# A change to a kernel

A Trainium2 kernel in Tile. Each change is traced through the code before it is run; then its result is given, and at the end why.

## The inputs

From the reference program:

~~~python
D_MODEL = 1024
BATCH = 1
SEQ = 2048
DEPTH = 2
CTX_LEN = 256
GRID_W = 64
HG_HEADS = 4
HG_DK = 64
HG_DV = 64
HG_W = HG_HEADS * HG_DV
MLA_HEADS = 4
MLA_NOPE = 128
MLA_ROPE = 64
MLA_DV = 128
MLA_Q_RANK = 256
MLA_KV_RANK = 128
MLA_QK = MLA_NOPE + MLA_ROPE
MLA_W = MLA_HEADS * MLA_DV
MLA_SCALE = MLA_QK ** -0.5
GLA_HEADS = 4
GLA_DK = 32
GLA_DV = 64
GLA_GATE_RANK = 16
GLA_TAU = 16.0
GLA_W = GLA_HEADS * GLA_DV
MIX_W = HG_W + MLA_W + GLA_W
CHUNK = 64
Q_BLOCK = 128
ROPE_BASE = 10000.0
ROPE_FREQS = MLA_ROPE // 4
NORM_EPS = 1e-6
FORGET_MIN = 1e-6
DEEPNORM_ALPHA = (2 * DEPTH) ** 0.25
DEEPNORM_BETA = (8 * DEPTH) ** -0.25
IN_SPLITS = (HG_HEADS * HG_DK, HG_HEADS * HG_DK, HG_HEADS * HG_DK, HG_W, HG_W,
             MLA_Q_RANK, MLA_KV_RANK, MLA_ROPE, MLA_W,
             GLA_HEADS * GLA_DK, GLA_HEADS * GLA_DK, GLA_W, GLA_GATE_RANK, GLA_GATE_RANK, GLA_W)
IN_W = sum(IN_SPLITS)
kernel_name = "hymba_hgrn2_mla_gla_prefix_trunk"
F32 = jnp.float32
def setup_inputs(seed: int = 0) -> dict:
    key = jax.random.key(seed)
    ks = jax.random.split(key, 19)
    def nrm(k, shape, s):
        return jax.random.normal(k, shape, F32) * s
    D = D_MODEL
    return {
        "x": nrm(ks[0], (BATCH, SEQ, D), 1.0),
        "c": nrm(ks[1], (BATCH, D), 1.0),
        "ctx": nrm(ks[2], (BATCH, CTX_LEN, D), 1.0),
        "c_ctx": nrm(ks[3], (D,), 1.0),
        "w_mod": nrm(ks[4], (DEPTH, D, 3 * D), 0.5 * D ** -0.5),
        "b_mod": nrm(ks[5], (DEPTH, 3 * D), 0.02),
        "w_in": nrm(ks[6], (DEPTH, D, IN_W), D ** -0.5),
        "w_out": nrm(ks[7], (DEPTH, MIX_W, D), DEEPNORM_BETA * MIX_W ** -0.5),
        "ln_g": 1.0 + nrm(ks[8], (DEPTH, D), 0.02),
        "ln_b": nrm(ks[9], (DEPTH, D), 0.02),
        "hg_lb_logits": nrm(ks[10], (DEPTH, 2, HG_HEADS * HG_DK), 0.5),
        "hg_norm_g": 1.0 + nrm(ks[11], (DEPTH, HG_DV), 0.02),
        "mla_q_norm_g": 1.0 + nrm(ks[12], (DEPTH, MLA_Q_RANK), 0.02),
        "mla_kv_norm_g": 1.0 + nrm(ks[13], (DEPTH, MLA_KV_RANK), 0.02),
        "mla_w_uq": nrm(ks[14], (DEPTH, MLA_Q_RANK, MLA_HEADS * MLA_QK), MLA_Q_RANK ** -0.5),
        "mla_w_ukv": nrm(ks[15], (DEPTH, MLA_KV_RANK, MLA_HEADS * (MLA_NOPE + MLA_DV)),
                          MLA_KV_RANK ** -0.5),
        "gla_w_a2": nrm(ks[16], (DEPTH, 2, GLA_GATE_RANK, GLA_HEADS * GLA_DK),
                         GLA_GATE_RANK ** -0.5),
        "gla_b_a": nrm(ks[17], (DEPTH, 2, GLA_HEADS * GLA_DK), 0.1),
        "gla_norm_g": 1.0 + nrm(ks[18], (DEPTH, GLA_DV), 0.02),
    }
def setup_inputs(seed=0):
    import zlib
    import numpy as np
    out = dict(_drawn_inputs(seed))
    spreads = {}
    factors = {'ctx': 8.0,
     'c_ctx': 8.0,
     'b_mod': 8.0,
     'hg_lb_logits': 8.0,
     'hg_norm_g': 8.0,
     'mla_q_norm_g': 8.0,
     'mla_kv_norm_g': 8.0,
     'mla_w_uq': 8.0,
     'mla_w_ukv': 3.131,
     'gla_w_a2': 6.224,
     'gla_b_a': 8.0,
     'gla_norm_g': 8.0}
    for name, (base, spread) in spreads.items():
        noise = np.random.default_rng([zlib.crc32(name.encode()), seed]).standard_normal(out[name].shape)
        drawn = base * np.exp(spread * noise) if base else spread * noise
        out[name] = __import__('jax').numpy.asarray(drawn.astype(out[name].dtype))
    for name, factor in factors.items():
        out[name] = (out[name] * factor).astype(out[name].dtype)
    return out
~~~

## The kernel

This version passes the check below. Parts that the changes do not touch are left out, as marked.

~~~python
from contextlib import ExitStack
import concourse.bass as bass
import concourse.tile as tile
from concourse import mybir
from concourse.masks import make_identity
F32 = mybir.dt.float32
F32R = mybir.dt.float32r
U8 = mybir.dt.uint8
AF = mybir.ActivationFunctionType
ALU = mybir.AluOpType
AX = mybir.AxisListType
PSUM = bass.MemoryType.PSUM
DRAM = bass.MemoryType.DRAM
P = 128
D = 1024
KD = D // P
CTX = 256
NCT = CTX // P
DEPTH = 2
TCOLS = 1024
NCOLS = 2016
ALPHA = float((2 * DEPTH) ** 0.25)
SCALE = float(192.0 ** -0.5)
EPS = 1e-6
FMIN = 1e-6
SEG = 128
def view(ap, offset, dims, parts=None):
    pd = list(ap.ap[0])
    if parts is not None:
        pd[1] = parts
    return bass.AP(ap.tensor, ap.offset + offset, [pd] + [list(d) for d in dims])
class Route:
    def __init__(self, make, *groups):
        self.pools = {}
        for tags in groups:
            pool = make()
            for t in tags.split():
                self.pools[t] = pool
    def tile(self, shape, dtype, tag=None, bufs=1, name=None):
        return self.pools[tag or name].tile(shape, dtype, tag=tag or name, bufs=bufs, name=name)
class Trunk:
    def __init__(self, ctx, tc, io, nlat):
        self.tc = tc
        self.nc = tc.nc
        self.io = io
        self.nlat = nlat
        self.nt = CTX + nlat
        self.ntiles = self.nt // P
        self.cpool = ctx.enter_context(tc.tile_pool(name="cpool", bufs=1))
        self.npool = 0
        self.dpool = ctx.enter_context(tc.tile_pool(name="dpool", bufs=1, space=DRAM))
        self.constants()
    def pool(self, ctx, psum=False):
        self.npool += 1
        kw = dict(space=PSUM) if psum else {}
        return ctx.enter_context(self.tc.tile_pool(name=f"pool{self.npool}", bufs=1, reuse_waits="tile", **kw))
    def split(self, hi, lo, src, hi_eng="act", lo_eng="dve"):
        nc = self.nc
        if hi_eng == "act":
            nc.scalar.copy(hi, src)
        else:
            nc.vector.tensor_copy(hi, src)
        if lo_eng == "pool":
            nc.gpsimd.tensor_tensor(lo, src, hi, op=ALU.subtract)
        else:
            nc.vector.tensor_tensor(lo, src, hi, op=ALU.subtract)
    def rsqrt(self, pool, v, n, name):
        r = pool.tile([P, n], F32, tag=name, name=name)
        self.nc.gpsimd.tensor_tensor(r, v, self.mhalf[:, :n], op=ALU.pow)
        return r
    def constants(self):
        nc, io, c = self.nc, self.io, self.cpool
        self.ident = c.tile([P, P], F32, name="ident")
        make_identity(nc, self.ident)
        self.mhalf = c.tile([P, 8], F32, name="mhalf")
        nc.vector.memset(self.mhalf, -0.5)
        self.mask = c.tile([P, 6, 64], U8, name="mask")
        with self.tc.tile_pool(name="cm", bufs=1) as cm:
            mf = cm.tile([P, 6, 64], F32, name="mf")
            nc.sync.dma_start(out=mf, in_=io["lmask"])
            nc.vector.tensor_copy(self.mask, mf)
    def scratch(self, l):
        d, c, nt = self.dpool, self.cpool, self.nt
        S = {}
        S["scT"] = c.tile([P, KD, 2], F32, name=f"scT{l}")
        S["shT"] = c.tile([P, KD, 2], F32, name=f"shT{l}")
        S["gate"] = d.tile([2, D], F32, name=f"gate{l}")
        S["F"] = d.tile([P, 2, 3, nt], F32, name=f"dF{l}")
        S["K"] = d.tile([P, 2, 2, nt], F32, name=f"dK{l}")
        S["GK"] = d.tile([P, nt], F32, name=f"dGK{l}")
        S["Q"] = d.tile([P, 3, nt], F32, name=f"dQ{l}")
        S["nat"] = d.tile([nt, 1536], F32, name=f"dnat{l}")
        S["cqT"] = d.tile([P, 2, nt], F32, name=f"dcq{l}")
        S["kT"] = d.tile([P, 2, nt], F32, name=f"dkT{l}")
        S["kN"] = d.tile([P, self.ntiles, P], F32, name=f"dkN{l}")
        S["sb"] = d.tile([P, self.ntiles, 2, 3, 64], F32, name=f"dsb{l}")
        S["y"] = d.tile([nt, D], F32, name=f"dy{l}")
        return S
    def silu_columns(self):
        nc, io, c = self.nc, self.io, self.cpool
        cs = c.tile([P, 2, KD], F32, name="cs")
        nc.sync.dma_start(out=cs[:, 0], in_=io["c"][0].rearrange("(k p) -> p k", p=P))
        nc.sync.dma_start(out=cs[:, 1], in_=io["c_ctx"].rearrange("(k p) -> p k", p=P))
        self.sc = c.tile([P, KD, 2], F32, name="sc")
        nc.scalar.activation(self.sc.rearrange("p k i -> p i k"), cs, AF.Sigmoid)
        nc.vector.tensor_mul(self.sc, self.sc, cs.rearrange("p i k -> p k i"))
    def mod_first(self, S, R, ps, first):
        nc, io = self.nc, self.io
        pm = [ps.tile([2, 512], F32, tag="pj", bufs=4, name="pm") for _ in range(4)]
        for k in range(KD):
            w = R.tile([P, 2 * D], F32, tag=("hh", "hl")[k % 2], bufs=4, name="wmod")
# ... lines 112 to 116 left out
        bm = R.tile([P, 24], F32, name="bmc")
        nc.sync.dma_start(out=bm, in_=io["bmod_cols"])
        row = R.tile([2, 2 * D], F32, tag="srow", name="mrow")
        pt = ps.tile([P, 2 * KD, 2], F32, tag="tz", name="pmt")
# ... lines 121 to 129 left out
    def mod_rest(self, S0, S1, R, bm0):
        nc, io = self.nc, self.io
        sr = R.tile([P, 2, D], F32, tag="srow", name="srow")
        nc.sync.dma_start(out=sr[:, 0], in_=io["c"].to_broadcast([P, D]))
        nc.sync.dma_start(out=sr[:, 1], in_=io["c_ctx"].unsqueeze(0).to_broadcast([P, D]))
        for i in range(2):
            for n in range(0, D, 512):
                sg = R.tile([P, 512], F32, tag="wmt", bufs=3, name="sgr")
                nc.scalar.activation(sg, sr[:, i, n:n + 512], AF.Sigmoid)
                nc.vector.tensor_mul(sr[:, i, n:n + 512], sr[:, i, n:n + 512], sg)
        mc = R.tile([P, 32, 2], F32, name="mc")
        b3 = bm0.unsqueeze(2)
        yield
        for j in range(32):
            mp = R.tile([P, 2, 2], F32, tag="mp", bufs=2, name="mp")
            ni = 2 if j < 24 else 1
            for n in range(2):
                cs = slice(n * 512, (n + 1) * 512)
                w = R.tile([P, 512], F32, tag="wmt", bufs=3, name="wmt")
                nc.sync.dma_start(out=w, in_=io["w_modT"][j * P:(j + 1) * P, cs])
                jk = R.tile([P, 512], F32, name="jkm")
# ... lines 151 to 160 left out
        bm = R.tile([P, 24], F32, name="bmd")
# ... lines 162 to 166 left out
        gc = R.tile([P, KD], F32, name="gcol")
# ... lines 168 to 170 left out
    def lower_bounds(self, S):
        nc, c = self.nc, self.cpool
        lg = c.tile([P, DEPTH, 4], F32, name="lg")
        nc.sync.dma_start(out=lg, in_=self.io["lb_cols"])
        mx = c.tile([P, 4], F32, name="lmx")
# ... lines 176 to 183 left out
        lb = c.tile([P, 4], F32, name="lb")
# ... lines 185 to 187 left out
        oml = c.tile([P, 4], F32, name="oml")
        nc.vector.tensor_scalar(oml, lb, -1.0, 1.0, op0=ALU.mult, op1=ALU.add)
        S["lb"], S["oml"] = lb, oml
    def gate_weights(self, l, S, R):
        nc, io, c = self.nc, self.io, self.cpool
        raw = R.tile([96, 2, P], F32, tag="jk", name="wa2r")
        nc.sync.dma_start(out=raw, in_=io["w_a2"][l])
        S["wa2"] = c.tile([96, 2, P], F32R, tag="wa2", name=f"wa2{l}")
        nc.vector.tensor_copy(S["wa2"], raw)
        nc.vector.tensor_tensor(S["wa2"][64:96], raw[64:96], S["wa2"][64:96], op=ALU.subtract)
        S["ba"] = c.tile([P, 2], F32, tag="ba", name=f"ba{l}")
        nc.sync.dma_start(out=S["ba"], in_=io["ba_cols"][l])
    def latent_weights(self, l, S, R, ps):
        nc, io, c = self.nc, self.io, self.cpool
        uq = R.tile([P, 4, 256], F32, tag="xt", bufs=3, name="uq")
        nc.sync.dma_start(out=uq, in_=io["uqT"][l].rearrange("h d r -> d h r"))
        uk = R.tile([P, 4, P], F32, tag="stg", bufs=4, name="uk")
        nc.scalar.dma_start(out=uk, in_=io["ukT"][l].rearrange("h d r -> d h r"))
        ur = R.tile([P, 2, 256], F32, tag="stg", bufs=4, name="ur")
        nc.scalar.dma_start(out=ur, in_=io["uqr"][l].rearrange("(b p) n -> p b n", p=P))
        S["mh"] = c.tile([P, 2, 4, P], F32R, tag="mh", name=f"mh{l}")
        S["ml"] = c.tile([P, 2, 4, P], F32R, tag="ml", name=f"ml{l}")
        for b in range(2):
            pw = ps.tile([P, 4, P], F32, tag="tr", bufs=2, name="pw")
# ... lines 212 to 214 left out
        S["urh"] = c.tile([P, 2, 256], F32R, tag="urh", name=f"urh{l}")
        S["url"] = c.tile([P, 2, 256], F32R, tag="url", name=f"url{l}")
        self.split(S["urh"], S["url"], ur)
        S["uv"] = c.tile([P, 4, P], F32, tag="uv", name=f"uv{l}")
        nc.sync.dma_start(out=S["uv"], in_=io["uv"][l].rearrange("r (h d) -> r h d", h=4))
    def xrows(self, l, t):
        if l > 0:
            return self.xs[t * P:(t + 1) * P, :]
        if t < NCT:
            return self.io["ctx"][0][t * P:(t + 1) * P, :]
        return self.io["x"][0][(t - NCT) * P:(t - NCT + 1) * P, :]
    def project(self, l, S, after):
        nc, io = self.nc, self.io
        with ExitStack() as ctx:
            R = Route(lambda: self.pool(ctx), "hh hl", "stg gcat gq gkv",
# ... lines 230 to 243 left out
            else:
                pad = R.tile([P, 64 * 64], F32, name="pad")
# ... lines 246 to 255 left out
            for nm, n in (("gcat", 512), ("gq", 256), ("gkv", 128)):
                S[nm] = R.tile([P, n], F32, name=nm)
# ... lines 258 to 289 left out
    GROUPS = ([(TCOLS + 1536, 224), (TCOLS + 1760, 256)] + [(256 * g, 256) for g in range(4)]
              + [(TCOLS + 256 * g, 256) for g in range(6)])
    NGROUP = len(GROUPS)
    def group_weights(self, l, R, g, first=False):
        nc = self.nc
        c0, n = self.GROUPS[g]
        wsrc = self.io["w_in"][l].rearrange("(k p) n -> p k n", p=P)
        wh = R.tile([P, KD, 256], F32R, tag="wh", bufs=2, name="wh")
        wl = R.tile([P, KD, 256], F32R, tag="wl", bufs=2, name="wl")
        for kk in range(2):
            w = R.tile([P, 4, 256], F32, tag="wraw", bufs=3, name="wraw")
            ks = slice(4 * kk, 4 * kk + 4)
            nc.sync.dma_start(out=w[:, :, :n], in_=wsrc[:, ks, c0:c0 + n])
            self.split(wh[:, ks, :n], wl[:, ks, :n], w[:, :, :n])
        return wh, wl
    def normed_pair(self, l, S, R, ps, pr, plain=False):
# ... lines 306 to 308 left out
        for j in range(2):
            xt = R.tile([P, D], F32, tag="xt", bufs=3, name="xt")
            nc.sync.dma_start(out=xt, in_=self.xrows(l, 2 * pr + j))
            st = R.tile([P, 2, 6], F32, tag="st", bufs=2, name="st")
            for i in range(2):
                nc.vector.bn_stats(st[:, i, :], xt[:, i * 512:(i + 1) * 512])
            mv = R.tile([P, 2], F32, tag="mv", bufs=2, name="mv")
            nc.vector.bn_aggr(mv, st)
            ve = R.tile([P, 1], F32, tag="ve", bufs=2, name="ve")
# ... lines 318 to 321 left out
        hf = R.tile([P, KD, 256], F32, tag="hf", bufs=2, name="hf")
        for kp in range(KD // 2):
            pt = ps.tile([P, 2, 2, P], F32, tag="tr", bufs=2, name="pt")
# ... lines 325 to 337 left out
    def modulate(self, S, hf, pr):
        who = 1 if 2 * pr < NCT else 0
        for k in range(KD):
            self.nc.scalar.activation(hf[:, k, :], hf[:, k, :], AF.Identity,
                                      bias=S["shT"][:, k, who:who + 1], scale=S["scT"][:, k, who:who + 1])
    def split_pair(self, R, hf):
        hh = R.tile([P, KD, 256], F32R, tag="hh", bufs=4, name="hh")
        hl = R.tile([P, KD, 256], F32R, tag="hl", bufs=4, name="hl")
        for k in range(0, KD, 4):
            ks = slice(k, k + 4)
            self.split(hh[:, ks], hl[:, ks], hf[:, ks], hi_eng="dve")
        return hh, hl
    def group(self, l, S, R, ps, g, w, h, pairs):
# ... lines 351 to 353 left out
        def natural(pr):
            pj = ps.tile([P, 2, 256], F32, tag="pj", bufs=4, name="pj")
            for j in range(2):
                tk = slice(j * P, (j + 1) * P)
                for k in range(KD):
                    for a, b in ((0, 0), (0, 1), (1, 0)):
                        nc.tensor.matmul(pj[:, j, :n], h[pr][a][:, k, tk], w[b][:, k, :n],
                                         start=(k == 0 and a + b == 0), stop=(k == KD - 1 and a == 1))
            return pj
        def transposed(pr):
            pj = ps.tile([P, 2, 256], F32, tag="pj", bufs=4, name="pj")
            for j in range(2):
                cs = slice(j * P, (j + 1) * P)
                for k in range(KD):
                    for a, b in ((0, 0), (1, 0), (0, 1)):
                        nc.tensor.matmul(pj[:, j, :], w[b][:, k, cs], h[pr][a][:, k, :],
                                         start=(k == 0 and a + b == 0), stop=(k == KD - 1 and b == 1))
            return pj
        def stage():
            return R.tile([P, 2, 256], F32, tag="stg", bufs=4, name="stg")
        if g == 0:
            xs = R.tile([P, 2, 3, 256], F32, tag="gxs", name="gxs")
# ... lines 376 to 423 left out
    def rope(self, pool, out, src, t, per_tile):
# ... lines 425 to 427 left out
        tbl = pool.tile([P, 2, 2, 64], F32, tag="ropt", bufs=2, name="ropt")
# ... lines 429 to 431 left out
        def table(c):
            return tbl[:, c, 0:nt, :] if per_tile else tbl[:, c, 0:1, :].to_broadcast([P, n, 64])
        ta = pool.tile([P, 4, 64], F32, tag="ropa", name="ropa")
        tb = pool.tile([P, 4, 64], F32, tag="ropb", name="ropb")
# ... lines 436 to 444 left out
    def rms(self, pool, pj, n, tag):
        nc = self.nc
        jk = pool.tile([P, 256], F32, tag="jk", name="jk")
        ss = pool.tile([P, 2], F32, tag="ss", bufs=2, name="ss")
        for j in range(2):
            nc.scalar.activation(jk[:, :n], pj[:, j, 0:n], AF.Square, accum_out=ss[:, j:j + 1])
        nc.vector.tensor_scalar(ss, ss, 1.0 / n, EPS, op0=ALU.mult, op1=ALU.add)
        return self.rsqrt(pool, ss, 2, tag)
    def key_latents(self, S, pp, ps, pj, pr, xs):
# ... lines 454 to 456 left out
        cn = pp.tile([P, 2, P], F32, tag="ltn", bufs=2, name="ltn")
# ... lines 458 to 460 left out
        kd = pp.tile([P, 2, 2, 64], F32, tag="lkd", bufs=2, name="lkd")
# ... lines 462 to 466 left out
        zh = pp.tile([P, 2, 32], F32R, tag="zh", name="zh")
        zn = pp.tile([P, 2, 96], F32, tag="zn", bufs=2, name="zn")
# ... lines 469 to 472 left out
        pt = ps.tile([P, 4, P], F32, tag="tr", bufs=2, name="ptl")
        pz = ps.tile([96, 2, P], F32, tag="tz", name="pz")
# ... lines 475 to 478 left out
        tt = pp.tile([P, 4, P], F32, tag="ltt", bufs=2, name="ltt")
        nc.scalar.copy(tt, pt)
        zaT = pp.tile([96, 256], F32R, tag="zaT", name="zaT")
        nc.scalar.copy(zaT, pz.rearrange("p j n -> p (j n)"))
        px = ps.tile([P, 2, 256], F32, tag="px", name="px")
# ... lines 484 to 486 left out
        tk = slice(pr * 256, pr * 256 + 256)
        nc.sync.dma_start(out=S["kT"][:, :, tk], in_=tt.rearrange("p (c j) n -> p c (j n)", c=2))
        nc.scalar.dma_start(out=S["kN"][:, t:t + 2, :], in_=cn)
    def query_latents(self, S, pp, ps, pj, pr):
        nc = self.nc
        r = self.rms(pp, pj, 256, "rsq")
        cn = pp.tile([P, 2, 256], F32, tag="lqn", name="lqn")
# ... lines 494 to 496 left out
        pt = ps.tile([P, 2, 2, P], F32, tag="tr", bufs=2, name="ptl")
# ... lines 498 to 500 left out
        tt = pp.tile([P, 2, 256], F32, tag="ltt", bufs=2, name="ltt")
        nc.scalar.copy(tt, pt.rearrange("p b j n -> p b (j n)"))
        nc.scalar.dma_start(out=S["cqT"][:, :, pr * 256:pr * 256 + 256], in_=tt)
    def gla_decay(self, S, pp, xs, pairs):
        nc = self.nc
        n = len(pairs)
        for d in range(2):
            x = xs[:, d, :n, :]
            a = pp.tile([P, 3, 256], F32, tag="gab", name="gab")[:, :n, :]
# ... lines 510 to 516 left out
    def head_rows(self, h):
        e, s = divmod(h, 4)
        if s < 2:
            return slice(s * P + 64 * e, s * P + 64 * e + 64), slice(64 * e, 64 * e + 64), s, h
        r = 64 * e + 32 * (s - 2)
        return slice(2 * P + r, 2 * P + r + 32), slice(r, r + 32), 2, h
    def chunk_products(self, rp, rps, kT, vt, name):
        nc = self.nc
        pk = rps.tile([P, 3, P], F32, tag="mi", name="pk")
        for b in range(3):
            nc.tensor.transpose(pk[:, b, :], kT[:, b, :], self.ident)
        kn = rp.tile([P, 3 * P], F32, tag="kn", bufs=2, name="kn")
        nc.scalar.copy(kn, pk.rearrange("p b n -> p (b n)"))
        pu = rps.tile([P, 2, 512], F32, tag="R", name=name)
        for h in (0, 1, 4, 5, 2, 3, 6, 7):
            ksl, rows, blk, vb = self.head_rows(h)
            for c in range(2):
                cs = slice(64 * c, 64 * c + 64)
                nc.tensor.matmul(pu[rows, c, blk * 64:blk * 64 + 64], kn[cs, ksl],
                                 vt[cs, vb * 64:vb * 64 + 64], start=True, stop=True,
                                 tile_position=(64 * c, rows.start))
        return pu
    def back_states(self, S, rp, rps):
        nc = self.nc
        st = rp.tile([P, 3, 64], F32, tag="sf", bufs=4, name="stb")
        nc.vector.memset(st, 0.0)
        for t in list(range(NCT))[::-1] + list(range(NCT, self.ntiles))[::-1]:
            tk = slice(t * P, (t + 1) * P)
            f = rp.tile([P, 1 + 3 * SEG], F32, tag="fa", bufs=2, name="bf")
            nc.gpsimd.memset(f[:, 0:1], 0.0)
            nc.sync.dma_start(out=f[:, 1:].rearrange("p (b n) -> p b n", b=3), in_=S["F"][:, 1, :, tk])
            k = rp.tile([P, 3, SEG], F32, tag="ka", bufs=2, name="bk")
            nc.scalar.dma_start(out=k[:, 0:2, :], in_=S["K"][:, 1, :, tk])
            nc.scalar.dma_start(out=k[:, 2, :], in_=S["GK"][:, tk])
            vt = rp.tile([P, 512], F32, tag="vg", bufs=2, name="bv")
            nc.sync.dma_start(out=vt, in_=S["nat"][tk, 0:512])
            pe = rp.tile([P, 3 * SEG], F32, tag="qa", name="bpe")
            nc.vector.tensor_tensor_scan(pe, f[:, 0:3 * SEG], self.reset, 0.0, op0=ALU.mult, op1=ALU.max)
            tt = rp.tile([P, 3, SEG // 64], F32, tag="btt", bufs=2, name="btt")
# ... lines 556 to 558 left out
            nc.vector.tensor_tensor(kf, kf, pe, op=ALU.mult)
            pu = self.chunk_products(rp, rps, k, vt, "pub")
            for c in (1, 0):
                nc.scalar.dma_start(out=S["sb"][:, t, c], in_=st)
                nst = rp.tile([P, 3, 64], F32, tag="sf", bufs=4, name="stb")
                for b in range(3):
                    nc.vector.scalar_tensor_tensor(
                        out=nst[:, b, :], in0=st[:, b, :], scalar=tt[:, b, c:c + 1],
                        in1=pu[:, c, b * 64:b * 64 + 64], op0=ALU.mult, op1=ALU.add)
                st = nst
            yield
    def recur(self, l, S, rp, rps):
# ... lines 571 to 573 left out
        st = rp.tile([P, 3, 64], F32, tag="sf", bufs=4, name="stf")
        nc.vector.memset(st, 0.0)
        for t in range(self.ntiles):
            tk = slice(t * P, (t + 1) * P)
            need = l < DEPTH - 1 or t >= NCT
            fa = rp.tile([P, 2, 3, SEG], F32, tag="fa", bufs=2, name="fa")
            nc.sync.dma_start(out=fa, in_=S["F"][:, :, :, tk])
            ka = rp.tile([P, 2, 3, SEG], F32, tag="ka", bufs=2, name="ka")
            for d in range(2):
                nc.scalar.dma_start(out=ka[:, d, 0:2, :], in_=S["K"][:, d, :, tk])
                nc.scalar.dma_start(out=ka[:, d, 2, :], in_=S["GK"][:, tk])
            vt = rp.tile([P, 1024], F32, tag="vg", bufs=2, name="vg")
            nv = 1024 if need else 512
            nc.sync.dma_start(out=vt[:, :nv], in_=S["nat"][tk, 0:nv])
            if need:
                qs = self.qs[t % 2]
                nc.sync.dma_start(out=qs[:, 0:2 * SEG].rearrange("p (b n) -> p b n", b=2), in_=S["Q"][:, 0:2, tk])
                for e in range(2):
                    for i in range(2):
                        r = 64 * e + 32 * i
                        nc.sync.dma_start(out=view(qs[r:r + 32], 2 * SEG + 64 * i, [[SEG, 2], [1, 64]]),
                                          in_=S["Q"][r:r + 32, 2, tk].rearrange("p (c n) -> p c n", c=2))
                sbt = rp.tile([P, 2, 3, 64], F32, tag="sbt", bufs=2, name="sbt")
                nc.scalar.dma_start(out=sbt, in_=S["sb"][:, t])
                qa = rp.tile([P, 2, L4], F32, tag="qa", name="qa")
                for d in range(2):
                    nc.vector.tensor_tensor(qa[:, 1 - d, 0:2 * SEG], qs[:, 0:2 * SEG],
                                            fa[:, d, 0:2, :].rearrange("p b n -> p (b n)"), op=ALU.mult)
                    pat = [[SEG, 2], [64, 2], [1, 64]]
                    nc.vector.tensor_tensor(view(qa[:, 1 - d], 2 * SEG, pat), view(qs[:], 2 * SEG, pat),
                                            view(fa[:, d, 2], 0, [[64, 2], [0, 2], [1, 64]]), op=ALU.mult)
                ksum = rp.tile([P, 3, SEG], F32, tag="km", bufs=2, name="ksum")
                nc.vector.tensor_tensor(ksum, ka[:, 0], ka[:, 1], op=ALU.add)
                acc = rp.tile([P, 2, 256], F32, tag="acc", bufs=2, name="acc")
            ta = fa
            for lv in range(-1, 6):
                c = 1 if lv < 0 else 1 << lv
                if need:
                    if lv < 0:
                        km = ksum
                    else:
                        km = rp.tile([P, 3, SEG], F32, tag="km", bufs=2, name="km")
                        nc.scalar.copy(km.rearrange("p b (a d c) -> p (b a) d c", d=2, c=c),
                                       view(ka[:], 0, [[2 * c, L3 // (2 * c)], [L3 + c, 2], [1, c]]))
                    self.level_scores(rps, km, qs if lv < 0 else qa, c, lv, acc)
                if lv < 0:
                    continue
                nb = L3 // (2 * c)
# ... lines 622 to 648 left out
                tn = rp.tile([P, 2, 3, SEG // (2 * c)], F32, tag=f"t{lv}", name=f"t{lv}")
                nc.vector.tensor_tensor(tn.rearrange("p d b n -> p (d b n)"), view(tap, 0, [[2, 2 * nb]]),
                                        view(tap, 1, [[2, 2 * nb]]), op=ALU.mult)
                ta = tn
            pu = self.chunk_products(rp, rps, ka[:, 0], vt, "puf")
            sts = []
            for c in range(2):
                sts.append(st)
                nst = rp.tile([P, 3, 64], F32, tag="sf", bufs=4, name="stf")
                for b in range(3):
                    nc.vector.scalar_tensor_tensor(
                        out=nst[:, b, :], in0=st[:, b, :], scalar=ta[:, 0, b, c:c + 1],
                        in1=pu[:, c, b * 64:b * 64 + 64], op0=ALU.mult, op1=ALU.add)
                st = nst
            if need:
                self.chunk_outputs(S, rp, rps, t, acc, qa, vt, sbt, sts)
            yield
    def level_scores(self, rps, km, q, c, lv, acc):
        nc = self.nc
        pa = rps.tile([P, 2, 512], F32, tag="R", name="pa")
        for sl in range(3):
            n = 128 if sl == 2 else 64
            for ch in range(2):
                tk = ch * 64
                o = sl * SEG + ch * n
                for e in range(2):
                    rows = slice(64 * e, 64 * e + 64)
                    if lv < 0:
                        mv = q[rows, o:o + n]
                    else:
                        mv = view(q[rows], o, [[2 * c, n // (2 * c)], [4 * SEG + c, 2], [1, c]])
                    nc.tensor.matmul(pa[64 * ch:64 * ch + 64, e, sl * 64:sl * 64 + n],
                                     km[rows, sl, tk:tk + 64], mv, start=True, stop=True,
                                     tile_position=(64 * e, 64 * ch))
        if lv < 0:
            nc.scalar.copy(acc, pa[:, :, 0:256])
        else:
            nc.vector.copy_predicated(
                acc.rearrange("p e (s i) -> p e s i", i=64),
                self.mask[:, lv, :].unsqueeze(1).unsqueeze(1).to_broadcast([P, 2, 4, 64]),
                pa[:, :, 0:256].rearrange("p e (s i) -> p e s i", i=64))
    def chunk_outputs(self, S, rp, rps, t, acc, qa, vt, sbt, sts):
        nc = self.nc
        for c in range(2):
            hs = slice(64 * c, 64 * c + 64)
            nc.scalar.copy(self.abd[hs, :, hs], acc[hs].rearrange("p e (s i) -> p (e s) i", i=64))
        po = rps.tile([P, 2, 512], F32, tag="R", name="po")
        for h in range(8):
            e, sl = divmod(h, 4)
            nc.tensor.matmul(po[:, e, sl * 64:sl * 64 + 64], self.abd[:, h, :], vt[:, h * 64:h * 64 + 64],
                             start=(sl == 0), stop=False, skip_group_check=True)
        for c in range(2):
            hs = slice(64 * c, 64 * c + 64)
            for sl in range(4):
                b = min(sl, 2)
                o = sl * SEG + 64 * c if sl < 2 else 2 * SEG + SEG * c + 64 * (sl - 2)
                for d in range(2):
                    for e in range(2):
                        rows = slice(64 * e, 64 * e + 64)
                        sv = sbt[rows, c, b, :] if d == 0 else sts[c][rows, b, :]
                        nc.tensor.matmul(po[hs, e, sl * 64:sl * 64 + 64], qa[rows, d, o:o + 64], sv,
                                         start=False, stop=(d == 1 and sl == 3), skip_group_check=True,
                                         tile_position=(64 * e, 64 * c))
        o = rp.tile([P, 512], F32, tag="o", bufs=2, name="o")
        nc.scalar.copy(o.rearrange("p (e n) -> p e n", e=2), po[:, :, 0:256])
        sq = rp.tile([P, 512], F32, tag="sq", name="sq")
        nc.vector.tensor_mul(sq, o, o)
        ss = rp.tile([P, 8], F32, tag="rss", bufs=2, name="rss")
        nc.vector.tensor_reduce(ss, sq.rearrange("p (h d) -> p h d", d=64), axis=AX.X, op=ALU.add)
        nc.vector.tensor_scalar(ss, ss, 1.0 / 64, EPS, op0=ALU.mult, op1=ALU.add)
        r = self.rsqrt(rp, ss, 8, "rrs")
        o3 = o.rearrange("p (h d) -> p h d", d=64)
        nc.vector.tensor_tensor(o3, o3, r.unsqueeze(2).to_broadcast([P, 8, 64]), op=ALU.mult)
        nc.vector.tensor_mul(o, o, vt[:, 512:1024])
        nc.sync.dma_start(out=S["y"][t * P:(t + 1) * P, 0:512], in_=o)
    def query_group(self, S, ap, aps, t):
        nc = self.nc
        G = {}
        cq = ap.tile([P, 2, 256], F32, tag="cq", bufs=2, name="cq")
        nc.sync.dma_start(out=cq, in_=S["cqT"][:, :, t * P:t * P + 256])
        ch = ap.tile([P, 2, 256], F32R, tag="cqh", name="cqh")
        cl = ap.tile([P, 2, 256], F32R, tag="cql", name="cql")
        self.split(ch, cl, cq)
        G["qh"], G["ql"] = [], []
        for hp in range(2):
            qh = ap.tile([P, 2, 256], F32R, tag="qh", bufs=4, name="qh")
            ql = ap.tile([P, 2, 256], F32R, tag="ql", bufs=4, name="ql")
            pq = aps.tile([P, 2, 256], F32, tag="mi", name="pq")
# ... lines 737 to 747 left out
        for j in range(2):
            pr = aps.tile([P, 256], F32, tag="mi", name="pr")
# ... lines 750 to 755 left out
            qn = ap.tile([P, 4, 2, 64], F32, tag="qn", name="qn")
# ... lines 757 to 762 left out
            pt = aps.tile([P, 4, P], F32, tag="mi", name="ptq")
            for h in range(4):
                nc.tensor.transpose(pt[:, h, :], qn[:, h].rearrange("p i f -> p (i f)"), self.ident)
            rh = ap.tile([P, 4, P], F32R, tag="rh", bufs=3, name="rh")
            rl = ap.tile([P, 4, P], F32R, tag="rl", bufs=3, name="rl")
# ... lines 768 to 771 left out
    def attend(self, S, K, ap, aps, G, t, j):
# ... lines 773 to 775 left out
        tk = slice(j * P, (j + 1) * P)
        mg = ap.tile([P, 512], F32, tag="mg", bufs=2, name="mg")
        nc.sync.dma_start(out=mg, in_=S["nat"][t * P:(t + 1) * P, 1024:1536])
        ym = ap.tile([P, 512], F32, tag="ym", bufs=2, name="ym")
        for hp in range(2):
            pexp, rinv = [], []
            for i in range(2):
                h = 2 * hp + i
                sx = ap.tile([P, self.nt], F32, tag="sx", bufs=3, name="sx")
                mx = ap.tile([P, 8], F32, tag="mx", bufs=2, name="mx")
                nb = 0
                for s in range(0, nk, 512):
                    n = min(512, nk - s)
                    pss = aps.tile([P, 512], F32, tag="s", bufs=2, name="pss")
# ... lines 790 to 798 left out
                nm = ap.tile([P, 1], F32, tag="nm", bufs=2, name="nm")
# ... lines 800 to 804 left out
                sm = ap.tile([P, 1], F32, tag="sm", bufs=4, name="sm")
                nc.scalar.activation(sx[:, :nk], sx[:, :nk], AF.Exp, bias=nm, accum_out=sm)
                ri = ap.tile([P, 1], F32, tag="ri", bufs=4, name="ri")
# ... lines 808 to 810 left out
            oc = aps.tile([P, 256], F32, tag="oc", name="oc")
            def weigh(kc, ph, pl):
                for c in range(2):
                    ks = slice((kc + c) * P, (kc + c + 1) * P)
                    nc.tensor.matmul(oc, K["cnh"][:, ks], ph[:, c, :], start=(kc + c == 0), stop=False)
                    nc.tensor.matmul(oc, K["cnl"][:, ks], ph[:, c, :], start=False, stop=False)
                for c in range(2):
                    ks = slice((kc + c) * P, (kc + c + 1) * P)
                    nc.tensor.matmul(oc, K["cnh"][:, ks], pl[:, c, :], start=False, stop=(kc + c == nch - 1))
            held = None
            for kc in range(0, nch, 2):
                pt = aps.tile([P, 2, 2, P], F32, tag="pt", bufs=2, name="ptp")
# ... lines 823 to 825 left out
                ph = ap.tile([P, 2, 256], F32R, tag="ph", bufs=2, name="ph")
                pl = ap.tile([P, 2, 256], F32R, tag="pl", bufs=2, name="pl")
# ... lines 828 to 832 left out
            os_ = ap.tile([P, 256], F32, tag="os", bufs=2, name="os")
            nc.scalar.copy(os_, oc)
            po = aps.tile([P, 2, P], F32, tag="mi", name="poa")
# ... lines 836 to 844 left out
    def mix(self, l, S):
        nc = self.nc
        with ExitStack() as ctx:
# ... lines 848 to 851 left out
            with self.tc.high_priority(offset=self.AHEAD):
                K = {nm: ap.tile([P, self.nt], F32R, name=nm) for nm in ("cth", "ctl", "ks", "cnh", "cnl")}
# ... lines 854 to 857 left out
                for i in range(3):
                    if i == 2:
                        G = self.query_group(S, ap, ps, order[0])
                    for s in range(0, self.nt, 512):
                        n = min(512, self.nt - s)
                        ks = slice(s, s + n)
                        w = ap.tile([P, 512], F32, tag="cq", bufs=2, name="kraw")[:, :n]
                        (nc.scalar if i % 2 else nc.sync).dma_start(out=w, in_=src[i][:, ks])
                        if i == 1:
                            nc.scalar.copy(K["ks"][:, ks], w)
                            nc.vector.tensor_tensor(K["ks"][64:128, ks], w[64:128, :], K["ks"][64:128, ks],
                                                    op=ALU.subtract)
# ... lines 870 to 872 left out
            self.reset = rp.tile([P, 3 * SEG], F32, name="reset")
            nc.gpsimd.memset(self.reset, 0.0)
            nc.gpsimd.memset(view(self.reset[:], 0, [[64, 3 * SEG // 64]]), 1.0)
            self.qs = [rp.tile([P, 4 * SEG], F32, name=f"qs{i}") for i in range(2)]
            for q in self.qs:
                nc.gpsimd.memset(q[:, 2 * SEG:4 * SEG], 0.0)
            self.abd = rp.tile([P, 8, P], F32, name="abd")
            nc.gpsimd.memset(self.abd, 0.0)
            def attention(G):
                for i, t in enumerate(order):
                    nxt = None
                    for j in range(2):
                        if j == 1 and i + 1 < len(order):
                            nxt = self.query_group(S, ap, ps, order[i + 1])
                        yield from self.attend(S, K, ap, ps, G, t + j, j)
                    G = nxt
            def recurrence():
                yield from self.back_states(S, rp, ps)
                yield from self.recur(l, S, rp, ps)
# ... lines 892 to 907 left out
    def output(self, l, S):
        nc, io = self.nc, self.io
        last = l == DEPTH - 1
        with ExitStack() as ctx:
            R = Route(lambda: self.pool(ctx), "yt", "woa", "sto mvo veo rso", "gate", "lng lnb", "z", "xto", "wob", "yhl")
            ps = Route(lambda: self.pool(ctx, psum=True), "low", "pz", "tr")
            nc.vector.memset(ps.tile([P, 512], F32, name="low")[:, 0:1], 0.0)
            wh, wl = [], []
            src = io["w_out"][l].rearrange("(k p) n -> p k n", p=P)
            for k in range(KD):
                w = R.tile([P, D], F32, tag="yt", bufs=2, name="woraw")
                nc.sync.dma_start(out=w, in_=src[:, k, :])
                tag, n = ("woa", 12) if k < 6 else ("wob", 4)
                wh.append(R.tile([P, D], F32R, tag=tag, bufs=n, name="woh"))
                wl.append(R.tile([P, D], F32R, tag=tag, bufs=n, name="wol"))
                self.split(wh[k], wl[k], w, lo_eng="dve" if k % 2 else "pool")
            gates = {}
            def gate(who):
                if who not in gates:
                    gates[who] = R.tile([P, D], F32, tag="gate", name="gate")
                    nc.sync.dma_start(out=gates[who], in_=S["gate"][who:who + 1, :].to_broadcast([P, D]))
                return gates[who]
            gate(0 if last else 1)
            lng = R.tile([P, D], F32, name="lng")
            lnb = R.tile([P, D], F32, name="lnb")
            nc.scalar.dma_start(out=lng, in_=io["ln_g"][l:l + 1, :].to_broadcast([P, D]))
            nc.scalar.dma_start(out=lnb, in_=io["ln_b"][l:l + 1, :].to_broadcast([P, D]))
            def turned(t):
                yt = R.tile([P, D], F32, tag="yt", bufs=2, name="yt")
                nc.sync.dma_start(out=yt, in_=S["y"][t * P:(t + 1) * P, :])
                yhl = R.tile([P, 2, KD, P], F32R, tag="yhl", bufs=2, name="yhl")
                yh, yl = yhl[:, 0], yhl[:, 1]
                for q in range(2):
                    pt = ps.tile([P, 4, P], F32, tag="tr", bufs=2, name="pty")
                    for i in range(4):
                        k = 4 * q + i
                        nc.tensor.transpose(pt[:, i, :], yt[:, k * P:(k + 1) * P], self.ident)
                    self.split(yh[:, 4 * q:4 * q + 4, :], yl[:, 4 * q:4 * q + 4, :], pt)
                return yh, yl
            tiles = list(range(NCT if last else 0, self.ntiles))
            nxt = turned(tiles[0])
            for t in tiles:
# ... lines 950 to 954 left out
                xt = R.tile([P, D], F32, tag="xto", bufs=2, name="xto")
                nc.scalar.dma_start(out=xt, in_=self.xrows(l, t))
                z = R.tile([P, D], F32, tag="z", bufs=2, name="z")
                for n in range(2):
                    cs = slice(n * 512, (n + 1) * 512)
                    pz = ps.tile([P, 512], F32, tag="pz", bufs=2, name="pzo")
# ... lines 961 to 966 left out
                st = R.tile([P, 2, 6], F32, tag="sto", bufs=2, name="sto")
                for i in range(2):
                    nc.vector.bn_stats(st[:, i, :], z[:, i * 512:(i + 1) * 512])
                mv = R.tile([P, 2], F32, tag="mvo", bufs=2, name="mvo")
                nc.vector.bn_aggr(mv, st)
                ve = R.tile([P, 1], F32, tag="veo", bufs=2, name="veo")
# ... lines 973 to 981 left out
    AHEAD = 600
    LEAD = 2
    WHEN = 2
    CHEAP = 0.2
    PACE = 2.5
    EARLY = 1000
    def run(self):
        self.xs = None
        S = [self.scratch(l) for l in range(DEPTH)]
        self.silu_columns()
        for l in range(DEPTH):
            self.project(l, S[l], S[1] if l == 0 else None)
            self.mix(l, S[l])
            if l < DEPTH - 1:
                self.xs_next = self.dpool.tile([self.nt, D], F32, name=f"xs{l}")
            self.output(l, S[l])
            if l < DEPTH - 1:
                self.xs = self.xs_next
def host_arrays(i):
# ... lines 1001 to 1007 left out
    def heads(a, b):
        r = []
        for e in range(2):
            for s in range(4):
                h, src = (2 * s + e, a) if s < 2 else (2 * e + s - 2, b)
                r.append(src[64 * h:64 * h + 64])
        return np.concatenate(r)
# ... lines 1015 to 1025 left out
    pos_c = np.tile(np.arange(64, dtype=f), nlat // 64)
    inv = f(1.0) / (f(10000.0) ** (np.arange(16, dtype=f) / f(16)))
    ang = (np.stack([pos_r, pos_c], -1)[:, :, None] * inv).astype(np.float64)
    cs, sn = np.cos(ang).astype(f), np.sin(ang).astype(f)
    j = np.arange(64)
    masks = []
    for lv in range(6):
        c = 1 << lv
        same = (j[:, None] // (2 * c)) == (j[None, :] // (2 * c))
        masks.append(same & ((j[:, None] // c) != (j[None, :] // c)))
    mask = np.stack(masks, 1).astype(np.float32)
# ... lines 1037 to 1055 left out
def build(nc, arrays, nlat):
    io = {}
    for name, a in arrays.items():
        io[name] = nc.dram_tensor(f"in_{name}_dram", a.shape, mybir.dt.from_np(a.dtype), kind="ExternalInput").ap()
    io["out"] = nc.dram_tensor("out_0_dram", (1, nlat, D), F32, kind="ExternalOutput").ap()
    with tile.TileContext(nc, schedule_with_timeline_sim=True) as tc, ExitStack() as ctx:
        Trunk(ctx, tc, io, nlat).run()
def kernel(**inputs):
    import concourse.bacc as bacc
    from concourse.bass_utils import run_bass_kernel_spmd
    arrays, nlat = host_arrays(inputs)
    nc = bacc.Bacc("TRN2", target_bir_lowering=False, num_devices=1)
    build(nc, arrays, nlat)
    r = run_bass_kernel_spmd(nc, [{f"in_{k}_dram": v for k, v in arrays.items()}], core_ids=[0])
    return r.results[0]["out_0_dram"]
~~~

## The check

Each version is built for the chip and then run in the instruction-level simulator with its race detector on. The run must end, and the outputs must be finite and agree with the reference within bounds. A version can fail by a data race, a semaphore race, a deadlock, NaN or inf, wrong values, a read of memory that it has not written, or a refusal by the build. The simulator fills memory that was never written with NaN and refuses most reads of bytes that still belong to an earlier tile. Tile gives a tile its slot at its first write; tiles of one tag take their slots in the order in which the code first writes them, while other ready work may be reordered; a deadlock over slots is found when the kernel is built.

## Change 1, to the kernel above

~~~diff
--- before.py
+++ after.py
@@ -689,14 +689,14 @@
                 pa[:, :, 0:256].rearrange("p e (s i) -> p e s i", i=64))
     def chunk_outputs(self, S, rp, rps, t, acc, qa, vt, sbt, sts):
         nc = self.nc
+        po = rps.tile([P, 2, 512], F32, tag="R", name="po")
         for c in range(2):
             hs = slice(64 * c, 64 * c + 64)
-            nc.scalar.copy(self.abd[hs, :, hs], acc[hs].rearrange("p e (s i) -> p (e s) i", i=64))
-        po = rps.tile([P, 2, 512], F32, tag="R", name="po")
-        for h in range(8):
-            e, sl = divmod(h, 4)
-            nc.tensor.matmul(po[:, e, sl * 64:sl * 64 + 64], self.abd[:, h, :], vt[:, h * 64:h * 64 + 64],
-                             start=(sl == 0), stop=False, skip_group_check=True)
+            for h in range(8):
+                e, sl = divmod(h, 4)
+                nc.tensor.matmul(po[hs, e, sl * 64:sl * 64 + 64], acc[hs, e, sl * 64:sl * 64 + 64],
+                                 vt[hs, h * 64:h * 64 + 64], start=(sl == 0), stop=False, skip_group_check=True,
+                                 tile_position=(64 * c, 64 * c))
         for c in range(2):
             hs = slice(64 * c, 64 * c + 64)
             for sl in range(4):
@@ -876,8 +876,6 @@
             self.qs = [rp.tile([P, 4 * SEG], F32, name=f"qs{i}") for i in range(2)]
             for q in self.qs:
                 nc.gpsimd.memset(q[:, 2 * SEG:4 * SEG], 0.0)
-            self.abd = rp.tile([P, 8, P], F32, name="abd")
-            nc.gpsimd.memset(self.abd, 0.0)
             def attention(G):
                 for i, t in enumerate(order):
                     nxt = None
~~~

### Trace

1. The diff, hunk by hunk.
- Hunk 1, `chunk_outputs`: `po` (PSUM, tag "R", [P,2,512] fp32, one 2 KiB bank per `e`) is declared before the loop. The two ScalarE copies into `self.abd` go. Eight full-array matmuls become sixteen 64x64 matmuls with stationary `acc[hs, e, ...]`, moving `vt[hs, ...]`, output `po[hs, e, ...]` and `tile_position=(64 * c, 64 * c)`.
- Hunk 2, `mix`: the tile `abd` and its GpSimd memset go.

2. Is the arithmetic the same? Before, `abd[hs, h, hs]` held `acc[hs, e, sl*64:sl*64+64]` with h = 4e + sl, and zeros off the diagonal blocks. So output rows hs were `acc[hs,e,sl].T @ vt[hs, h]`. The new matmul computes that product directly.
- c=0, h=0: `po[0:64,0,0:64]`, start True.
- c=0, h=5: e=1, sl=1, `po[0:64,1,64:128]` from `vt[0:64,320:384]`.
- c=1, h=7: `po[64:128,1,192:256]` from `acc[64:128,1,192:256]` and `vt[64:128,448:512]`.
All indices stay within `acc` [P,2,256] and the loaded part of `vt`.

3. Are the operands legal and written? `acc` and `vt` are fp32 SBUF tiles starting at partition 64c, and the output starts at partition 64c. The Trainium skill, "TensorE: Matmul & The Clock Gate", requires the tile row to match the operands' start partition and the tile column to match the output's; both are 64c. `acc` is written whole by `nc.scalar.copy(acc, pa[:, :, 0:256])` at lv=-1 and then by `copy_predicated`. TensorE is a new reader on another engine, and Tile tracks that read. With `bufs=2`, the slot is released after these matmuls.

4. Do the written-bits hold? A start clears its bank only on the quadrants written. For c=0, h=0 clears bank e=0 in quadrants 0-1, and sl=1..3 overwrite cleared columns. h=4 does the same in bank e=1. For c=1, h=0 and h=4 clear quadrants 2-3 and leave the c=0 bits alone. The later `start=False` matmuls find columns 0:256 set in all four quadrants and accumulate. This suspicion closes on `start=(sl == 0)` being inside the `c` loop.

5. Does the earlier `rps.tile` call for `po` cause a slot deadlock? The slot comes at the first write, still after `pu` of tag "R", whose readers are the `scalar_tensor_tensor` updates in `recur`. Those do not depend on `po`, so no cycle forms. Lines 622 to 648 and 848 to 851 are left out. `abd` has no other printed use.

6. Do different row tiles now write one bank? The Trainium skill, "PSUM — Partial Sum Buffer", states that different row tiles may not access one bank at once and that software must synchronise them. It reports a collision when two row tiles of one tiling mode write one bank and quadrant. Tile gives two TensorE instructions only queue order.
Old writers of bank e: a full-array matmul over all rows, then the second loop with `tile_position=(64 * e, 64 * c)`. Bank 0 took row tile 0 only and bank 1 row tile 64 only. `level_scores` and `chunk_products` likewise index the bank by the row tile (`pa[.., e, ..]` with row 64e, `pu[rows, c, ..]` with row 64c).
New writers, in issue order:
- c=0, h=0..3: row 0, bank 0, quadrants 0-1
- c=0, h=4..7: row 0, bank 1, quadrants 0-1
- c=1, h=0..3: row 64, bank 0, quadrants 2-3
- c=1, h=4..7: row 64, bank 1, quadrants 2-3
- second loop, c=0, sl=0, d=0: e=0 is row 0, bank 0, quadrants 0-1; e=1 is row 64, bank 1, quadrants 0-1, onto `po[0:64,1,0:64]`, which row 0 wrote
- second loop, c=1, e=0: row 0, bank 0, quadrants 2-3, which row 64 wrote
Each bank now takes both row tiles, and two of these pairs share quadrant and bytes.

7. Does anything order those pairs? The same TensorE page says matmuls on different row groups overlap with starts about 4 ns apart. They end in program order, but a later one may start before an earlier one ends. No printed line places a semaphore between two `po` matmuls. Waits on `qa`, `sbt` or `sts` concern other engines and do not wait for the earlier matmul to finish. Between c=0, h=7 and the second-loop write to bank 1 lie nine matmuls, and between c=0, h=3 and c=1, h=0 in bank 0 lie four. That spacing may separate them in time, but it is not synchronisation. The removed copies carried only the acc→abd and abd→TensorE waits, and neither covered this.

8. Forecast. Values, bits, bounds and slots close. The cross-row-tile writes to one bank remain, first met at t=0 of layer 0, where c=1, h=0 (row 64) follows row 0 into bank 0. The expected failure is a PSUM bank conflict. A refusal at build ranks second, and a pass through spacing is possible.

Verdict before the run: it fails with a data race (chance of passing: 33 in 100).

### Result

The version failed with a data race.

~~~text
PsumBankConflict: PSUM bank conflict (core 0): PE WRITE(po_11464) and the earlier PE WRITE(po_11464) both use PSUM bank 2, partitions 0-31, and nothing orders them: the earlier instruction is PE instruction #7380 and engine PE is only synchronized with PE instructions through #7364. PSUM collision: two Tensor Engine matmuls from different row tiles (stationary operands at SBUF partitions 0 and 64, tiling mode 64x64) write the same PSUM bank quadrant (partitions 0-63 and 0-63) without ordering. The PE array runs different row tiles of one tiling mode concurrently; on trn2 this is NRT error 1004 (PSUM_COLLISION) at 4 or more fp32 columns per matmul and silently wrong sums at 1-2 columns.
Prior Instruction I-11472 :  PE Matmult out=[dt.float32@po_11464_set+704:[[1024, 64], [1, 64]]] in=[dt.float32@vg_11256_set+448:[[1024, 64], [1, 64]], dt.float32@acc_11272_set+448:[[512, 64], [1, 64]]] start_tensor_calc=False stop_tensor_calc=False tile_size=(64, 64) tile_position=(0, 0) 
Current Instruction I-11482 :  PE Matmult out=[dt.float32@po_11464_set+512:[[1024, 64], [1, 64]]] in=[dt.float32@sbt_11263_set+24576:[[384, 64], [1, 64]], dt.float32@qa_11265_set+65536:[[1024, 64], [1, 64]]] start_tensor_calc=False stop_tensor_calc=False tile_size=(64, 64) tile_position=(64, 0) 
~~~

## Trying a fix

Steps 6 and 7 found this. The prior matmul (`vg`+448, `acc`+448) is c=0, h=7, row 0; the current one (`qa`+65536, tile_position (64, 0)) is the second loop's e=1, row 64. Both write bank e=1, partitions 0-63. Each bank needs one row tile.

~~~diff
--- before.py
+++ after.py
@@ -695,6 +695,7 @@
             for h in range(8):
                 e, sl = divmod(h, 4)
-                nc.tensor.matmul(po[hs, e, sl * 64:sl * 64 + 64], acc[hs, e, sl * 64:sl * 64 + 64],
-                                 vt[hs, h * 64:h * 64 + 64], start=(sl == 0), stop=False, skip_group_check=True,
+                oo = sl * 64 + (256 if e != c else 0)
+                nc.tensor.matmul(po[hs, c, oo:oo + 64], acc[hs, e, sl * 64:sl * 64 + 64],
+                                 vt[hs, h * 64:h * 64 + 64], start=(h == 0), stop=False, skip_group_check=True,
                                  tile_position=(64 * c, 64 * c))
         for c in range(2):
@@ -708,8 +709,13 @@
                         sv = sbt[rows, c, b, :] if d == 0 else sts[c][rows, b, :]
                         nc.tensor.matmul(po[hs, e, sl * 64:sl * 64 + 64], qa[rows, d, o:o + 64], sv,
-                                         start=False, stop=(d == 1 and sl == 3), skip_group_check=True,
+                                         start=(e != c and sl == 0 and d == 0),
+                                         stop=(d == 1 and sl == 3), skip_group_check=True,
                                          tile_position=(64 * e, 64 * c))
         o = rp.tile([P, 512], F32, tag="o", bufs=2, name="o")
         nc.scalar.copy(o.rearrange("p (e n) -> p e n", e=2), po[:, :, 0:256])
+        for c in range(2):
+            hs = slice(64 * c, 64 * c + 64)
+            os = slice(256 * (1 - c), 256 * (1 - c) + 256)
+            nc.vector.tensor_tensor(o[hs, os], o[hs, os], po[hs, c, 256:512], op=ALU.add)
         sq = rp.tile([P, 512], F32, tag="sq", name="sq")
         nc.vector.tensor_mul(sq, o, o)
~~~

Bank 0 now takes only row tile 0 and bank 1 only row tile 64. Where e differs from c, the direct product goes to the spare columns 256:512 and VectorE adds it to `o`. One start opens each bank on each 64-partition half, before any column there is used. PSUM size stays the same. The remaining risks are a written-bits slip and the new VectorE reads of `po`; each has one PSUM input, and Tile orders it. A pass is expected. Chance of passing: 88 in 100.

The patched version passed the check.

The pass confirms the cause and cures the fault: each bank of `po` takes one row tile, with no waits added between matmuls. "Each bank needs one row tile" is stricter than the message, which speaks of a bank quadrant. Given up is PSUM accumulation of the direct product where e differs from c; two VectorE adds join it. The copies through `abd` stay gone. The patched version was not run on a chip.

## Why change 1 failed

The rule comes from the message and the Trainium skill, "PSUM — Partial Sum Buffer", which measured collisions per bank and quadrant, but also quotes a vendor ban on the whole bank. Before the change, the first writes were full-array matmuls through `abd`, another tiling mode, and the second loop gave bank e row 64e only.

An overlap of these two 64-column matmuls on a chip gives error 1004. Whether it survives nine intervening matmuls is not run.

The trace in hindsight. Steps 6 and 7 decided it, and the count of nine matmuls holds (8 + 1).

The pair that step 8 names, c=1, h=0 after row 0 in bank 0, is indeed the first to put both row tiles in one bank of `po`. It writes quadrants 2-3 against 0-1 and was not reported; the reported pair also shares its quadrants.

The result shows that spacing does not satisfy the checker and that the build accepts the kernel. The patched version removes the shared-quadrant pairs and the different-quadrant pairs from `po`. Step 5 rested partly on left-out lines. Step 7 is false in "carried only the acc→abd and abd→TensorE waits": `abd` was one tile rewritten for every `t` with `need`, so the copies also waited for the previous tile's matmuls that read it. That wait did not order the reported pair either.

The pass bears out the product of step 2, whose operands the patch keeps. The start placement of step 4 was changed by the patch.

To carry over. When a full-array matmul is replaced by tiled matmuls, list bank, quadrants and row tile for every TensorE write to that PSUM tile, the unchanged loops included. Two row tiles of one tiling mode on one bank quadrant need explicit ordering, even at disjoint columns and several matmuls apart; giving each row tile its own bank, as the patch does, avoids the need.
